# A change to a kernel

A Trainium2 kernel in raw Bass. Each change is traced through the code before it is run; then its result is given, and at the end why.

## The inputs

From the reference program:

~~~python
D_MODEL = 1024
BATCH = 1
SEQ = 256
DEPTH = 2
HEAD_DIM = 64
MOBA_HEADS = 8
MOBA_BLOCK = 256
MOBA_TOPK = 3
SB_HEADS = 8
MLA_HEADS = 8
MLA_Q_LORA = 256
MLA_KV_LORA = 128
MLA_NOPE = 64
MLA_ROPE = 32
MLA_V = 64
MLA_QK = MLA_NOPE + MLA_ROPE
ROPE_THETA = 500000.0
PARTIAL_ROT = HEAD_DIM // 4
Q_BLOCK = 128
D_FF = 2816
N_BRANCH = 3
BRANCH_W = 512
N_SUB = 3
EPS = 1e-6
MOBA_W = MOBA_HEADS * HEAD_DIM
SB_W = SB_HEADS * HEAD_DIM
SPLIT_1 = 3 * MOBA_W
SPLIT_2 = SPLIT_1 + 3 * SB_W
SPLIT_3 = SPLIT_2 + MLA_Q_LORA
SPLIT_4 = SPLIT_3 + MLA_KV_LORA
SPLIT_5 = SPLIT_4 + MLA_ROPE
N_IN = SPLIT_5 + N_BRANCH * D_MODEL
ROPE_THETA_2 = 10000.0
NORM_EPS = 1e-6
BIG = 1e9
NSA_HEADS = 8
NSA_KV_GROUPS = 2
NSA_HEADS_PER_GROUP = NSA_HEADS // NSA_KV_GROUPS
CMP_BLOCK = 32
CMP_STRIDE = 16
CMP_HIDDEN = 256
SLC_BLOCK = 64
SLC_TOPK = 16
WINDOW = 512
NSA_WIDTH = NSA_HEADS * HEAD_DIM
NSA_KV_WIDTH = NSA_KV_GROUPS * HEAD_DIM
DIFF_HEADS = 4
DIFF_QK_WIDTH = DIFF_HEADS * 2 * HEAD_DIM
def setup_inputs(seed=0):
    out = dict(first_inputs(seed))
    for name, value in second_inputs(seed + 1).items():
        if name != "x":
            out[name + "_2"] = value
    return out
def setup_inputs(seed=0):
    import zlib
    import numpy as np
    out = dict(_drawn_inputs(seed))
    spreads = {}
    factors = {'mla_q_norm': 4.281,
     'cmp_pos_k_2': 25.289,
     'cmp_k_w2_2': 2.675,
     'cmp_pos_v_2': 5.178,
     'diff_lq1_2': 4.712,
     'diff_lk1_2': 8.0,
     'diff_lq2_2': 3.483,
     'diff_lk2_2': 8.0,
     'diff_subln_2': 4.208,
     'sgu_norm_2': 8.0,
     'b_merge_2': 8.0,
     'sgu_b_2': 3.443,
     'ffn_norm_2': 2.92}
    for name, (base, spread) in spreads.items():
        noise = np.random.default_rng([zlib.crc32(name.encode()), seed]).standard_normal(out[name].shape)
        drawn = base * np.exp(spread * noise) if base else spread * noise
        out[name] = __import__('jax').numpy.asarray(drawn.astype(out[name].dtype))
    for name, factor in factors.items():
        out[name] = (out[name] * factor).astype(out[name].dtype)
    return out
~~~

## The kernel

This version passes the check below. Parts that the changes do not touch are left out, as marked.

~~~python
import math
from collections import Counter
from contextlib import ExitStack, contextmanager
import numpy as np
import concourse.bass as bass
from concourse import mybir
F32 = mybir.dt.float32
F32R = mybir.dt.float32r
I32 = mybir.dt.int32
ALU = mybir.AluOpType
ACT = mybir.ActivationFunctionType
AX = mybir.AxisListType
P = 128
S = 256
D = 1024
KD = D // P
DEPTH = 2
# ... lines 18 to 27 left out
C_CMP, N_CMP = 32, (S - 32) // 16 + 1
G = 2
# ... lines 30 to 68 left out
LAYER1 = {
    "a_ready": 22, "ada_full0": 36, "ada_full1": 36, "ada_used": 72, "arg_ready": 8, "e_ready": 16, "fills":
    37, "g_chunks": 22, "gates": 12, "gt_ready": 2, "gu_free": 22, "gb_ready": 22, "ga_ready": 22, "ub_ready": 22, "ua_ready": 22, "h_ready": 27, "hh_ready": 3, "hi_ready":
# ... lines 72 to 76 left out
    "bank_done": 8, "t2_ready": 27, "t_ready": 16, "tile_used": 105, "w_ready": 8, "x_ready": 9, "y_ready":
# ... lines 78 to 89 left out
LAYER2 = {
    "a_ready": 11, "aux_out": 5, "aux_ready": 5, "cl_ready": 1, "cp_ready": 1, "cs_ready": 1, "ct_out": 1,
    "ct_ready": 2, "cx_ready": 1, "e_ready": 24, "fills": 32, "g_chunks": 11, "gates": 12, "gh_pre": 1,
    "gh_ready": 1, "gl_ready": 1, "gu_free": 11, "gb_ready": 11, "ga_ready": 11, "ub_ready": 11, "ua_ready": 11, "h_ready": 16, "hi_ready": 75, "hx_ready": 2,
# ... lines 94 to 97 left out
    "sm_ready": 24, "sq_ready": 2, "stat_ready": 2, "bank_done": 5, "t2_ready": 16, "t_ready": 20,
# ... lines 99 to 118 left out
    def counts(self, name):
        self.n[name] += 1
        return self.sems[name], UNIT.get(name, 1)
    def next(self, name, k=1):
        self.n[name] += k
        return self.sems[name], self.value(name, self.n[name])
# ... lines 125 to 129 left out
        before = Counter(self.n)
# ... lines 131 to 136 left out
        before = Counter(self.n)
# ... lines 138 to 146 left out
def build(nc, w, ada, xin, cin, posin, const_in, block1_in, par1_in, block2_in, norms2_in, final_in, out):
    ctx = ExitStack()
    with ctx:
# ... lines 150 to 156 left out
        hhi, hlo = hx[:, 0, :, :], hx[:, 1, :, :]
# ... lines 158 to 176 left out
        norms2_all = sb("norms2_all", [DEPTH * 16])
# ... lines 178 to 196 left out
        ps = ctx.enter_context(nc.psum_tensor("ps", [P, 8, 512], F32))
# ... lines 198 to 206 left out
        def p1(layer, name, i=0, n=None):
# ... lines 208 to 215 left out
        H_BANK = (6, 7, 0, 1)
# ... lines 217 to 221 left out
        names = ["raw_full0", "raw_full1", "raw_full2", "hi_ready", "lo_ready", "tile_used",
                 "ada_full0", "ada_full1", "ada_used", "c_ready", "block1_over", "gt_ready", "first_used",
                 "x_ready", "sq_ready", "bank_done", "bsq_ready", "ga_rms", "gb_rms", "xsq_ready", "x_rms", "u_ready", "u1_ready", "tr_ready",
                 "gcol_ready", "grow_out", "mods_ready", "stat_ready", "t2_ready", "hh_ready", "h_ready",
# ... lines 226 to 315 left out
        class Instance:
            def __init__(self, q, k, units, scale, turns, values, pair_units, rows, double_turn, fused=False,
                         halves=True):
                self.q, self.k, self.units, self.scale = q, k, units, scale
# ... lines 320 to 336 left out
        def _(sp):
# ... lines 338 to 363 left out
            def exchange(dst, src, heads, half, ready):
                for head in heads:
                    for a, b in ((head, head + half), (head + half, head)):
                        sp.dma_start(dst[a:a + half], src[b:b + half]).then_inc(sems[ready], 16)
# ... lines 368 to 420 left out
        def _(pe):
# ... lines 422 to 446 left out
            def features(bank, slot, width=256, chunks=2):
                if fresh_h[0]:
                    for k in range(KD):
                        pe.wait_ge(*T.next("h_ready"))
                        for i in range(chunks):
                            col = k * width + i * P
                            last = blocks(ps[:, bank, i * S:(i + 1) * S],
                                          [(whi[:, slot, col:col + P], wlo[:, slot, col:col + P],
                                            hhi[:, k, :], hlo[:, k, :])],
# ... lines 456 to 461 left out
            def chunk(bank, slot, i, width=256):
                return blocks(ps[:, bank, i * S:(i + 1) * S],
                              [(whi[:, slot, k * width + i * P:k * width + (i + 1) * P],
                                wlo[:, slot, k * width + i * P:k * width + (i + 1) * P],
                                hhi[:, k, :], hlo[:, k, :]) for k in range(KD)])
# ... lines 467 to 472 left out
            def tokens(bank, slot):
                for t in range(2):
                    last = blocks(ps[:, bank, t * S:(t + 1) * S],
                                  [(hhi[:, k, t * P:(t + 1) * P], hlo[:, k, t * P:(t + 1) * P],
# ... lines 477 to 487 left out
            def turn_rows():
                for t in range(2):
                    for c_ in range(2):
                        pe.wait_ge(*T.next("u1_ready" if (t, c_) == (1, 0) else "u_ready"))
                        for m in range(4 * c_, 4 * c_ + 4):
                            at = (m % 2) * S + t * P
                            last = nc.tensor.transpose(ps[:, H_BANK[m // 2], at:at + P],
# ... lines 495 to 503 left out
            def wait_h(n):
                pe.wait_ge(*T.next("h_ready", n))
# ... lines 506 to 521 left out
            def turn(ins, u):
# ... lines 523 to 528 left out
                src = bufB[:, 0 if ins.fused else u % 2, :]
                for i in range(3):
                    last = nc.tensor.transpose(ps[:, bank, i * P:(i + 1) * P], src[:, i * P:(i + 1) * P], ident)
# ... lines 532 to 633 left out
            def output_projection(gate=None):
                def rows(slot, lower, c, t):
                    return blocks(ps[:, 2 * t + c, :],
                                  [(hhi[:, 4 * lower + k, t * P:(t + 1) * P], hlo[:, 4 * lower + k, t * P:(t + 1) * P],
# ... lines 638 to 647 left out
                if gate is not None:
# ... lines 649 to 653 left out
                keep_busy(28 if gate is not None else 12, 7)
                turn_rows()
                keep_busy(8, 2)
            def features_wide(bank, slot):
                order = [(i, k) for k in range(KD) for i in range(2)] if fresh_h[0] else \
                    [(i, k) for i in range(2) for k in range(KD)]
                for i, k in order:
                    if fresh_h[0] and i == 0:
                        pe.wait_ge(*T.next("h_ready"))
# ... lines 663 to 665 left out
                    last = mm(ps[:, bank + i, 0:S], wlo[:, slot, col:col + P], hhi[:, k, :],
# ... lines 667 to 677 left out
            def down(parity, first=False, end=False, gate=None):
                slot = tile()
                pe.wait_ge(*T.next("a_ready"))
                if gate is not None:
# ... lines 682 to 708 left out
            for layer in range(DEPTH):
                with T.layer(LAYER1):
# ... lines 711 to 734 left out
                    def beside_sticks(s):
                        if s == 0:
                            slot = tile()
                            bank = open_fill()
                            blocks(ps[0:96, bank, 0:S], [(whi[:, slot, k * 96:(k + 1) * 96],
                                                          wlo[:, slot, k * 96:(k + 1) * 96],
                                                          hhi[:, k, :], hlo[:, k, :]) for k in range(KD)])\
# ... lines 742 to 964 left out
        def _(act):
            T = Tally(act, sems)
            A = nc.scalar.activation
            def split_high():
# ... lines 969 to 973 left out
                A(whi[:, slot, :], raw[:, slot, :], ACT.Copy).then_inc(*T.counts("hi_ready"))
# ... lines 975 to 986 left out
            def take(dst, scale=1.0, rows=P):
                A(dst, taken(rows).rearrange("p (a s) -> p a s", a=2) if len(dst.shape) == 3 else taken(rows),
                  ACT.Copy, scale=scale).then_inc(*T.counts("pj_out"))
            def squares(src, n, ready, dst=None):
                for j in range(n // 2):
                    if ready:
                        act.wait_ge(*T.next(ready))
                    A((sq if dst is None else dst)[:, 2 * j:2 * j + 2, :], src[:, 2 * j:2 * j + 2, :], ACT.Square)\
# ... lines 995 to 999 left out
            def root(n=1, bank=6):
                act.wait_ge(*T.next("stat_ready"))
                A(rstd[:, 0:n, :], ps[:, bank, 0:n * S].rearrange("p (c s) -> p c s", c=n), ACT.Ln, bias=c("eps"))
                act.drain()
                A(rstd[:, 0:n, :], rstd[:, 0:n, :], ACT.Exp, scale=-0.5).then_inc(*T.counts("rstd_ready"))
            def side(c_):
                return slice(512 * c_, 512 * c_ + 512)
            def add_square(src, t, c_, sums):
                return A(res[:, t, side(c_)], src, ACT.Square, accum_out=sums[:, t, c_:c_ + 1])
            def first_half(sums, t, col):
                act.drain()
                A(part[:, col:col + 1], sums[:, t, 0:1], ACT.Identity, bias=c("eps"), scale=1.0 / D)
            def row_root(sums, t, col, dst, ready, after=None):
                act.drain()
                if after:
                    act.wait_ge(*T.next(after))
                A(part[:, col:col + 1], sums[:, t, 1:2], ACT.Ln, bias=part[:, col:col + 1], scale=1.0 / D)
                act.drain()
                A(dst[:, t:t + 1], part[:, col:col + 1], ACT.Exp, scale=-0.5).then_inc(*ready)
            def x_square(t, c_):
                act.wait_ge(*T.next("x_ready"))
                add_square(x[:, t, side(c_)], t, c_, x_sums)
                if c_ == 0:
                    first_half(x_sums, t, 2 + t)
            def result_square(t, c_):
                add_square(ps[:, 2 * t + c_, :], t, c_, r_sums).then_inc(*T.counts("bsq_ready"))
                if c_ == 0:
                    first_half(r_sums, t, t)
            def unit_rows(order):
                for t, c_ in order:
                    x_square(t, c_)
                    if (t, c_) == (0, 1):
                        row_root(x_sums, 0, 2, r_x, T.counts("x_rms"))
                row_root(x_sums, 1, 3, r_x, T.counts("x_rms"), "xsq_ready")
                act.drain()
                A(unit_x[:, 1, side(0)], x[:, 1, side(0)], ACT.Copy, scale=r_x[:, 1:2]).then_inc(*T.counts("u1_ready"))
            def sublayer_end(plain, order, dones, midway=None):
                if plain:
                    for i, name in enumerate(dones):
                        T.n[name] += 1
                        if i == 1 and midway:
                            midway()
                    unit_rows(order[0:3])
                    return
                for i, (t, c_) in enumerate(order):
                    act.wait_ge(*T.next(dones[i]))
                    result_square(t, c_)
                    if c_ == 1:
                        row_root(r_sums, t, t, r_res, T.counts("gb_rms" if t else "ga_rms"))
                    if i == 1 and midway:
                        midway()
                unit_rows(((0, 0), (0, 1), (1, 0)))
            def sublayer_begin(gain, shift=None, new_gain=True):
                if new_gain:
                    act.wait_ge(*T.next("mods_ready"))
                for m in range(KD):
# ... lines 1056 to 1066 stand in the diff
                act.wait_ge(*T.nth("o_ready", T.n["o_ready"]))
                A(dst, ps[:, 3, 0:S], ACT.Copy).then_inc(*T.counts("yhi_ready"))
            def exps(ins, u, t0):
                act.wait_ge(*T.next("sm_ready"))
                if u >= 2:
                    act.wait_ge(*T.nth("t_ready", t0 + (u // 2 if ins.fused else u - 1)))
                for i, (a, b) in enumerate(((0, 128), (128, 384))):
                    last = A(bufB[:, u % 2, a:b], bufA[:, u % 2, a:b], ACT.Exp, bias=nmax[:, u % 2, i:i + 1],
                             scale=-1.0, accum_out=esum[:, u % 2, i:i + 1])
                last.then_inc(*T.counts("e_ready"))
            def turned(ins, u, o0):
                act.wait_ge(*T.next("t_ready"))
                if u >= 2:
                    act.wait_ge(*T.nth("o_ready", o0 + u - 1))
                bank = 7 if ins.double_turn and u % 2 else 2
                A(bufC[:, u % 2, :], ps[:, bank, 0:384], ACT.Copy).then_inc(*T.counts("pt_ready"))
            def attend(ins, n, beside):
                t0, o0 = T.n["t_ready"], T.n["o_ready"]
                for s in range(ins.units - 2):
                    split_ahead()
                    exps(ins, s, t0)
                    if not ins.fused:
                        if s >= 2:
                            turned(ins, s - 2, o0)
                        if s >= 3 and (s - 2) % ins.pair_units == 0:
                            pair_taken(yhi[:, n % 2, (s - 3) // ins.pair_units, :], ins.pair_units)
                    beside(s)
                    if ins.fused:
                        if s >= 2 and s % 2 == 0:
                            turned(ins, s // 2 - 1, o0)
                return t0, o0
            def sticks(n, beside, earlier=0):
                r0, o0 = T.n["r_ready"], T.n["o_ready"] + earlier
                for s in range(HEADS + 3):
                    if s < HEADS:
                        split_ahead()
                    if 2 <= s <= HEADS + 1:
                        u = s - 2
                        act.wait_ge(*T.next("arg_ready"))
                        if u >= 2:
                            act.wait_ge(*T.nth("o_ready", o0 + u - 1))
                        A(bufC[:, u % 2, :], bufA[:, u % 2, :], ACT.Exp).then_inc(*T.counts("w_ready"))
                    if s >= HEADS:
                        split_ahead()
                    latent = s in (2, 4)
                    if latent:
                        beside(s)
                    if s < HEADS:
                        act.wait_ge(*T.next("zm_ready"))
                        if s >= 2:
                            act.wait_ge(*T.nth("r_ready", r0 + s - 1))
                        l = bufB[:, s % 2, :]
                        A(l, bufA[:, s % 2, :], ACT.Abs)
                        act.drain()
                        A(l, l, ACT.Exp, scale=-1.0)
                        act.drain()
                        A(l, l, ACT.Ln, bias=1.0).then_inc(*T.counts("l_ready"))
# ... lines 1124 to 1128 left out
            def gate(i, columns, later):
# ... lines 1130 to 1134 left out
                for j in range(2):
                    last = A(gs[:, 2 * i + j, :], bank[:, j * S:(j + 1) * S], ACT.Identity if later else ACT.Tanh,
                             scale=0.5, bias=columns[:, j:j + 1])
                last.then_inc(*T.counts("pj_out"))
            def gate_into(dst, n, half, i, free):
# ... lines 1140 to 1143 left out
                for j in range(2):
                    last = A(dst[:, 2 * i + j, :], bank[:, j * S:(j + 1) * S], ACT.Tanh, scale=0.5,
                             bias=gate_b[:, c0 + j:c0 + j + 1])
# ... lines 1147 to 1160 left out
            def merged_part(half):
                act.wait_ge(*T.nth("m_free", T.n["gates"] // 2 - 1 + half))
                A(hhi[:, 4 * half:4 * half + 4, :], merged[:, 4 * half:4 * half + 4, :], ACT.Copy, scale=0.5)\
# ... lines 1164 to 1181 left out
            def ffn(plain, more=True):
                def gate_up():
# ... lines 1184 to 1186 left out
                    A(gate_sum, ps[:, 4:6, S:2 * S], ACT.Copy).then_inc(*T.counts("gb_ready"))
# ... lines 1188 to 1191 left out
                    A(up_sum, ps[:, 6:8, S:2 * S], ACT.Copy).then_inc(*T.counts("ub_ready"))
# ... lines 1193 to 1220 left out
            for layer in range(DEPTH):
                with T.layer(LAYER1):
                    sublayer_begin(modf[:, 0, 8:16], modf[:, 0, 0:8])
                    if layer == 0:
                        act.wait_ge(sems["raw_full1"], 16)
                        A(whi[:, 1, :], raw[:, 1, :], ACT.Copy).then_inc(sems["hi_ready"], 1)
                    ffn(False)
                    sublayer_begin(modf[:, 1, 8:16], modf[:, 1, 0:8])
# ... lines 1229 to 1234 left out
                    def beside_moba(s):
                        tile_done()
                        if s < 4:
                            take(set_b[:, 2 * s:2 * s + 2, :], scale=HD ** -0.5 if s < 2 else 1.0)
# ... lines 1239 to 1250 left out
                    A(cq_raw[:, 2, :], taken()[:, 0:S], ACT.Copy).then_inc(*T.counts("pj_out"))
# ... lines 1252 to 1254 left out
                    def beside_sticks(s):
                        if s == 0:
# ... lines 1257 to 1259 left out
                            A(kr, ps[64:96, 4 + T.n["pj_out"] % 2, 0:S], ACT.Copy).then_inc(*T.counts("pj_out"))
                            for i in range(3):
                                act.wait_ge(*T.next("t2_ready"))
                                A(smallhi[:, i * S:(i + 1) * S], set_a[:, 4 + i, :], ACT.Copy)\
# ... lines 1264 to 1303 left out
                    sublayer_begin(modf[:, 2, 8:16], modf[:, 2, 0:8])
                    ffn(False)
            for layer in range(DEPTH):
                with T.layer(LAYER2):
                    sublayer_begin(norms2_all[:, 16 * layer:16 * layer + 8], None, False)
# ... lines 1309 to 1317 left out
                    for i in range(2):
                        for g in range(G):
                            A(x2[0:64, i, g, :], bank[64 * g:64 * g + 64, i * S:(i + 1) * S], ACT.Copy)
                            last = A(x2[64:128, i, g, 0:255], bank[64 * g:64 * g + 64, i * S + 1:(i + 1) * S], ACT.Copy)
                    last.then_inc(*T.counts("pj_out"))
                    for i in range(2):
                        act.wait_ge(*T.next("part_ready"))
                        bank = taken()
                        for g in range(G):
                            for half in range(2):
                                last = A(set_a[64 * half:64 * half + 64, 8 + 2 * i + g, :],
                                         bank[64 * g:64 * g + 64, 0:S], ACT.Copy)
# ... lines 1330 to 1333 left out
                        A(xhi[i][:, 0:480], xb32[i], ACT.Copy).then_inc(*T.counts("hx_ready"))
                    tile_done()
                    A(gT[0:24, :], taken(24)[:, 0:S], ACT.Tanh, scale=0.5).then_inc(*T.counts("pj_out"))
                    def aux(dst, src):
                        act.wait_ge(*T.next("aux_ready"))
                        A(dst, src, ACT.Copy).then_inc(*T.counts("aux_out"))
# ... lines 1340 to 1360 left out
                    for i in range(2):
                        act.wait_ge(*T.next("ct_ready"))
                        last = A(merged[0:N_CMP, 4 * i:4 * i + 4, :].rearrange("p a b -> p (a b)"),
                                 ps[0:N_CMP, 2 + 4 * i:4 + 4 * i, :].rearrange("p a b -> p (a b)"), ACT.Copy)
# ... lines 1365 to 1417 left out
                    A(rsum[:, 0, :], rsum[:, 0, :], ACT.Ln, bias=c("eps"), scale=1.0 / 512)
                    act.drain()
                    A(rsum[:, 0, :], rsum[:, 0, :], ACT.Exp, scale=-0.5).then_inc(*T.counts("vr_ready"))
                    split_high()
                    for i in range(2):
                        root(2, 6 + i)
                        for j in range(2):
                            act.wait_ge(*T.next("odt_ready"))
                            A(yhi[:, 1, 2 * i + j, :], odt[:, 2 * i + j, :], ACT.Copy, scale=lam[:, 5:6])\
# ... lines 1427 to 1432 left out
                    A(yhi[:, 0, :, :], set_b[:, 0:4, :], ACT.Copy).then_inc(*T.counts("gh_ready"))
# ... lines 1434 to 1443 left out
                    sublayer_begin(norms2_all[:, 16 * layer + 8:16 * layer + 16], None, False)
                    ffn(True, layer < DEPTH - 1)
        @block.vector
        def _(v):
            T = Tally(v, sems)
            tt, ts, stt = nc.vector.tensor_tensor, nc.vector.tensor_scalar, nc.vector.scalar_tensor_tensor
# ... lines 1450 to 1456 left out
            def split_low():
                slot = T.n["lo_ready"] % RING
                v.wait_ge(*T.next("hi_ready"))
                tt(wlo[:, slot, :], raw[:, slot, :], whi[:, slot, :].bitcast(F32), ALU.subtract)\
# ... lines 1461 to 1473 left out
            def shift_scale(layer, s):
# ... lines 1475 to 1477 left out
                stt(out=modf[:, s, 8:16], in0=modf[:, s, 8:16], scalar=1.0, in1=p1(layer, "norm_pre", 8 * s, 8),
                    op0=ALU.add, op1=ALU.mult)
                v.drain()
            def gate_of(layer, s, weight):
                v.drain()
                tt(modf[:, s, 16:24], modc[:, s, 16:24], p1(layer, "ada_b", 24 * s + 16, 8), ALU.add)
                v.drain()
                stt(out=modf[:, s, 16:24], in0=modf[:, s, 16:24], scalar=1.0, in1=p1(layer, "norm_post", 8 * s, 8),
                    op0=ALU.add, op1=ALU.mult)
                if weight != 1.0:
                    v.drain()
                    ts(modf[:, s, 16:24], modf[:, s, 16:24], weight, None, ALU.mult)
                v.drain()
            def root():
                v.wait_ge(*T.next("rstd_ready"))
            def side(c_):
                return slice(512 * c_, 512 * c_ + 512)
            def gated(t, c_):
                v.wait_ge(*T.next("bsq_ready"))
                tt(res[:, t, side(c_)], ps[:, 2 * t + c_, :], g_row[:, side(c_)], ALU.mult)
            def add_result(t, ready):
                v.drain()
                v.wait_ge(*T.next(ready))
                for c_ in range(2):
                    last = stt(out=x[:, t, side(c_)], in0=res[:, t, side(c_)], scalar=r_res[:, t:t + 1],
                               in1=x[:, t, side(c_)], op0=ALU.mult, op1=ALU.add)
                    if (t, c_) != (1, 1):
                        last.then_inc(*T.counts("x_ready"))
            def add_plain(t, c_, done):
                v.wait_ge(*T.next(done))
                last = tt(x[:, t, side(c_)], x[:, t, side(c_)], ps[:, 2 * t + c_, :], ALU.add)
                if (t, c_) != (1, 1):
                    last.then_inc(*T.counts("x_ready"))
            def square_last():
                v.drain()
                last = x[:, 1, side(1)]
                nc.vector.tensor_tensor_reduce(res[:, 1, side(1)], last, last, 1.0, 0.0, ALU.mult, ALU.add,
                                               x_sums[:, 1, 1:2]).then_inc(*T.counts("xsq_ready"))
            def unit_rows():
                for t, c_ in ((0, 0), (0, 1), (1, 1)):
                    if (t, c_) != (0, 1):
                        v.wait_ge(*T.next("x_rms"))
                    ts(unit_x[:, t, side(c_)], x[:, t, side(c_)], r_x[:, t:t + 1], None, ALU.mult)\
                        .then_inc(*T.counts("u_ready"))
            def take_gate():
                v.wait_ge(*T.next("grow_out"))
                nc.vector.tensor_copy(g_row, ps[:, 4:6, :].rearrange("p b s -> p (b s)"))
            def sublayer_end(plain, order, dones):
                if plain:
                    for i, (t, c_) in enumerate(order):
                        add_plain(t, c_, dones[i])
                else:
                    for name in dones:
                        T.n[name] += 1
                    v.drain()
                    for t, c_ in order:
                        gated(t, c_)
                        if c_:
# ... lines 1536 to 1543 stand in the diff
                        v.drain()
                    tt(hlo[:, m, :], h32[:, m, :], hhi[:, m, :].bitcast(F32), ALU.subtract)\
                        .then_inc(*T.counts("h_ready"))
                split_low()
            def new_gain():
                v.nop().then_inc(*T.counts("mods_ready"))
            def new_gate():
                v.nop().then_inc(*T.counts("gcol_ready"))
            def rope(plain, turned, dst, cos, sin, ready):
                v.wait_ge(*T.next(ready))
                tt(turned, turned, sin, ALU.mult)
                tt(plain, plain, cos, ALU.mult)
                v.drain()
                tt(dst, plain, turned, ALU.add).then_inc(*T.counts("rope_done"))
                v.drain()
            def masks(ins, u, e0):
                bank = T.n["s_ready"] % 2
                v.wait_ge(*T.next("s_ready"))
                if u >= 2:
                    v.wait_ge(*T.nth("e_ready", e0 + u - 1))
                apart()
                for i, (a, b, m) in enumerate(((0, 128, c("negmask")[:, 128:256]), (128, 384, c("negmask")))):
                    last = nc.vector.tensor_tensor_reduce(bufA[:, u % 2, a:b], ps[:, bank, a:b], m, -ins.scale, 3e38,
                                                          ALU.add, ALU.min, nmax[:, u % 2, i:i + 1])
                last.then_inc(*T.counts("sm_ready"))
            def norms(ins, u, factor):
                v.wait_ge(*T.next("e_ready"))
                r = rsum[:, u % 2, :]
                nc.vector.reciprocal(r, esum[:, u % 2, :])
                v.drain()
                if factor is not None:
                    tt(r, r, factor, ALU.mult)
                    v.drain()
                elif ins.fused and u % 2:
                    ts(r, r, lam[:, 4:5], None, ALU.mult)
                    v.drain()
                for i, (a, b) in enumerate(((0, 128), (128, 384))):
                    if ins.fused and u % 2:
                        last = stt(out=bufB[:, 0, a:b], in0=bufB[:, 1, a:b], scalar=r[:, i:i + 1],
                                   in1=bufB[:, 0, a:b], op0=ALU.mult, op1=ALU.add)
                    else:
                        last = ts(bufB[:, u % 2, a:b], bufB[:, u % 2, a:b], r[:, i:i + 1], None, ALU.mult)
                if not ins.fused or u % 2:
                    last.then_inc(*T.counts("p_ready"))
            def pair_low(n, pair):
                v.wait_ge(*T.next("yhi_ready"))
                tt(ylo[:, n % 2, pair, :], ps[:, 3, 0:S],
                   yhi[:, n % 2, pair, :].bitcast(F32), ALU.subtract).then_inc(*T.counts("y_ready"))
            def attend(ins, n, beside, factor=lambda u: None):
                e0, o0 = T.n["e_ready"], T.n["o_ready"]
                for s in range(ins.units - 2):
                    early = ins.halves and s >= 2 and s % 2 == 0
                    if early:
                        norms(ins, s - 1, factor(s - 1))
# ... lines 1598 to 1611 left out
            def sticks(n, beside):
                w0 = T.n["w_ready"]
                for s in range(HEADS + 3):
# ... lines 1615 to 1626 left out
                    if 1 <= s <= HEADS:
                        u = s - 1
                        v.wait_ge(*T.next("l_ready"))
                        stt(out=bufB[:, u % 2, :], in0=bufA[:, u % 2, :], scalar=0.0, in1=bufB[:, u % 2, :],
# ... lines 1631 to 1636 left out
            def merge_step(k, n, half, later=False, at=gs, bank=6):
# ... lines 1638 to 1647 left out
                if n == 0:
                    stt(out=m, in0=at, scalar=1.0, in1=branch, op0=ALU.add, op1=ALU.mult)\
                        .then_inc(*T.counts("m_free"))
                else:
                    stt(out=at, in0=at, scalar=1.0, in1=branch, op0=ALU.add, op1=ALU.mult)
# ... lines 1653 to 1657 left out
            def merged_part(half):
                v.wait_ge(*T.next("mh_ready"))
                a, b = 4 * half, 4 * half + 4
                stt(out=hlo[:, a:b, :], in0=merged[:, a:b, :], scalar=0.5, in1=hhi[:, a:b, :].bitcast(F32),
                    op0=ALU.mult, op1=ALU.subtract)\
# ... lines 1663 to 1683 left out
            def ffn(ada_units=0, after=lambda: None, more=True, plain=False, own_gate=None):
                chunk = [0]
                modulations = modc[:, :, :].rearrange("p a b -> p (a b)")
                def unit(i, own):
                    if own is not None:
# ... lines 1689 to 1691 left out
                def ada(step, turn=None, count=ada_units):
                    def units():
# ... lines 1694 to 1697 left out
                        if turn is not None:
# ... lines 1699 to 1701 left out
                    if ada_units == 0 or (ada_units == 2 and turn is None):
                        return
                    units()
                def gate_up(own=None):
# ... lines 1706 to 1721 left out
                    tt(ylo[:, parity, 0:2, :], a32, yhi[:, parity, 0:2, :].bitcast(F32), ALU.subtract)\
# ... lines 1723 to 1725 left out
                if own_gate is not None:
                    unit(2, own_gate)
                ada(0)
                gate_up(own_gate if own_gate is None else own_gate + 3)
                tile_done(False)
                if own_gate is not None:
# ... lines 1732 to 1753 left out
            for i, quarter in enumerate((0.25, 0.0)):
                ts(kf, ang, 1.0 / (2 * math.pi), quarter, ALU.mult, ALU.add)
                v.drain()
                ts(kf, kf, ROUND, ROUND, ALU.add, ALU.subtract)
                v.drain()
                r = tables2[:, i, :]
                stt(out=r, in0=kf, scalar=-PI2[0], in1=ang, op0=ALU.mult, op1=ALU.add)
                v.drain()
                stt(out=r, in0=kf, scalar=-PI2[1], in1=r, op0=ALU.mult, op1=ALU.add)
                v.drain()
                stt(out=r, in0=kf, scalar=-PI2[2], in1=r, op0=ALU.mult, op1=ALU.add)
# ... lines 1765 to 1789 left out
            for layer in range(DEPTH):
                with T.layer(LAYER1):
# ... lines 1792 to 1794 left out
                    sublayer_begin()
                    ts(gate_b[:, 0:24], p1(layer, "b_gate"), 0.5, None, ALU.mult)
                    ffn(ada_units=3, after=lambda: (gate_of(layer, 0, 0.5), new_gate(), shift_scale(layer, 1), new_gain()))
                    sublayer_begin()
# ... lines 1799 to 1831 left out
                    def beside_sticks(s):
                        if s == 0:
# ... lines 1834 to 1838 left out
                            for i in range(3):
                                g = p1(layer, "q_norm", i, 1) if i < 2 else p1(layer, "kv_norm")
                                stt(out=set_a[:, 4 + i, :], in0=cq_raw[:, i, :], scalar=g, in1=rstd[:, i // 2, :],
                                    op0=ALU.mult, op1=ALU.mult).then_inc(*T.counts("t2_ready"))
                            v.drain()
                            for i in range(3):
                                v.wait_ge(*T.next("hh_ready"))
                                tt(smalllo[:, i * S:(i + 1) * S], set_a[:, 4 + i, :],
                                   smallhi[:, i * S:(i + 1) * S].bitcast(F32), ALU.subtract)\
                                    .then_inc(*T.counts("h_ready"))
                        elif s == 8:
                            rope_q(3)
                            if T.n["lo_ready"] < T.n["tile_used"] + RING:
                                split_low()
                        elif s in (1, 3, 5, 6, 7, 9):
                            merge_step({1: 0, 3: 1, 5: 2, 6: 0, 7: 1, 9: 2}[s], 0, s // 6, True)
                        elif s == 2:
                            tile_done(False)
                            T.n["pj_out"] += 4
                        elif s == 4:
                            T.n["pj_out"] += 6
                            tile_done(False)
                            rope_q(0)
                        if s == 3:
                            rope(kr, rot_kr, kr_turned, cosm, sinm, "rot_kr")
                        elif s in (5, 6):
                            rope_q(s - 4)
                        if s in (1, 2):
                            last_modulation(7 + s)
                    sticks(1, beside_sticks)
                    def beside_mla(s):
                        merge_step(s % 3, 1, s // 3)
                        if s < 5:
                            last_modulation(10 + s)
                    if layer == DEPTH - 1:
                        v.nop().then_inc(sems["block1_over"], 1)
                    e0, _ = attend(mla, 2, beside_mla)
                    norms(mla, 5, None)
                    masks(mla, 6, e0)
                    masks(mla, 7, e0)
                    pair_low(2, 1)
                    norms(mla, 6, None)
                    last_modulation(15)
                    merge_step(0, 2, 0)
                    norms(mla, 7, None)
                    pair_low(2, 2)
                    merge_step(1, 2, 0)
                    pair_low(2, 3)
                    last_merge(lambda half: last_modulation(16 + half))
                    output_projection(False, lambda: (gate_of(layer, 1, 1.0), new_gate(), shift_scale(layer, 2), new_gain()))
                    sublayer_begin()
                    more = layer < DEPTH - 1
                    def last_gate():
                        gate_of(layer, 2, 0.5)
                        new_gate()
                        if more:
                            shift_scale(layer + 1, 0)
                            v.nop().then_inc(sems["mods_ready"], 1)
                    ffn(ada_units=2 if more else 0, after=last_gate, own_gate=18)
            v.wait_ge(*T.next("tab_ready"))
# ... lines 1899 to 1905 stand in the diff
                        v.wait_ge(*T.next(f"rot_in{i}"))
                        turned, scaled = set_a[:, 4 + 2 * i:6 + 2 * i, :], rstd[:, :, :]
                        tt(scaled, set_a[:, 2 * i:2 * i + 2, :], over(cos2, 2), ALU.mult)
                        tt(turned, turned, over(sin2, 2), ALU.mult)
                        v.drain()
                        tt(turned, turned, scaled, ALU.add).then_inc(*T.counts("rope_done"))
                        v.drain()
                    def rope_diff(i):
                        x_ = set_b[:, 2 * i:2 * i + 2, :]
                        rope(x_, rot_sb[i], x_, over(cos2, 2), over(sin2, 2), f"rot_in{i}")
                    lv = c2("lvec")
                    for i in range(2):
                        last = nc.vector.tensor_tensor_reduce(lv[:, 128 * i:128 * i + 64], lv[:, 128 * i:128 * i + 64],
                                                              lv[:, 128 * i + 64:128 * i + 128], 1.0, 0.0,
                                                              ALU.mult, ALU.add, lam[:, i:i + 1])
                    last.then_inc(*T.counts("lam_pre"))
                    for i in range(2):
                        tile_done(False)
                    tile_done()
                    T.n["pj_out"] += 3
                    v.wait_ge(*T.nth("pj_out", T.n["pj_out"]))
                    for kind in range(2):
                        pos = c2("pos")[:, 16 * kind:16 * kind + 16]
                        for g in range(G):
                            for half in range(2):
                                src = x2[:, kind, g, 16 * half:16 * half + 240].rearrange("p (n c) -> p c n", c=16)
                                dst = xb32[kind].rearrange("p (c g n) -> p c g n", g=G, n=N_CMP)[:, 8 * half:8 * half + 8, g, :]
                                last = tt(dst, src[:, 0:16:2, :], over(pos[:, 8 * half:8 * half + 8], N_CMP, 2), ALU.add)
                        last.then_inc(*T.counts("xb32_ready"))
                    v.wait_ge(*T.next("lam_exp"))
                    stt(out=lam[:, 4:5], in0=lam[:, 3:4], scalar=lam[:, 2:3], in1=c("lam_init")[:, 2 * layer:2 * layer + 1],
                        op0=ALU.subtract, op1=ALU.subtract)
                    tt(lam[:, 5:6], c2("subln"), c("lam_init")[:, 2 * layer + 1:2 * layer + 2], ALU.mult)
                    for i in range(2):
                        tile_done(False)
                        rope_copy(i)
                        v.wait_ge(*T.next("hx_ready"))
                        tt(xlo[i][:, 0:480], xb32[i], xhi[i][:, 0:480].bitcast(F32), ALU.subtract)\
                            .then_inc(*T.counts("xb_ready"))
                    for i in range(8):
                        tile_done(False)
                        if i < 2:
                            k_ = set_a[:, 8 + 2 * i:10 + 2 * i, :]
                            rope(k_, rot_k[i], k_, over(cos2, 2), over(sin2, 2), f"rot_in{2 + i}")
                        elif i == 4:
                            rope_diff(0)
                    rope_diff(1)
                    T.n["pj_out"] += 10
                    v.wait_ge(*T.next("cl_ready"))
                    l30 = cmpl.rearrange("p (h a) -> p h a", h=HEADS)
                    l15 = cmpl.rearrange("p (a n) -> p a n", n=N_CMP)
                    for i in range(2):
                        stt(out=l30[:, i:HEADS:2, :], in0=ps[:, 6 + i, 0:120].rearrange("p (h a) -> p h a", h=HEADS // 2),
# ... lines 1959 to 1962 left out
                    tt(l15, l15, over(cml[:, 0, :], N_CMP, 2), ALU.subtract).then_inc(*T.counts("cs_ready"))
# ... lines 1964 to 2003 left out
                        else:
                            merge_step(s - 3, 0, 0)
                    e0, o0 = attend(diff, 1, beside_diff)
                    norms(diff, 5, None)
                    masks(diff, 6, e0)
                    masks(diff, 7, e0)
                    norms(diff, 6, None)
                    norms(diff, 7, None)
                    whole_taken(2, o0)
                    merge_step(0, 0, 1)
                    merge_step(1, 0, 1)
                    whole_taken(3, o0)
                    merge_step(2, 0, 1)
                    v.wait_ge(*T.next("vq_ready"))
                    tt(rsum[:, 0, :], esum[:, :, 0], esum[:, :, 1], ALU.add).then_inc(*T.counts("vsum_ready"))
                    T.n["sq_ready"] += 2
                    v.wait_ge(*T.next("vr_ready"))
                    for t in range(2):
                        last = ts(vg[:, t, :], vg[:, t, :], rsum[:, 0, t:t + 1], None, ALU.mult)
                    last.then_inc(*T.counts("vs_ready"))
                    split_low()
                    for i in range(2):
                        root()
                        for j in range(2):
                            tt(odt[:, 2 * i + j, :], od[:, 2 * i + j, :], rstd[:, j, :], ALU.mult)\
                                .then_inc(*T.counts("odt_ready"))
                    for i in range(4):
                        v.wait_ge(*T.next("oh_ready"))
                        last = stt(out=ylo[:, 1, i, :], in0=odt[:, i, :], scalar=lam[:, 5:6],
                                   in1=yhi[:, 1, i, :].bitcast(F32), op0=ALU.mult, op1=ALU.subtract)
                    last.then_inc(*T.counts("ol_ready"))
                    v.wait_ge(*T.next("sg_ready"))
                    sg = ps[:, 0:2, :].rearrange("p b (g s) -> p (b g) s", g=2)
                    for g in range(4):
                        stt(out=set_b[:, g, :].rearrange("p (n t) -> p n t", n=2),
                            in0=sg[:, g, :].rearrange("p (n t) -> p n t", n=2), scalar=c2("sgu_norm")[:, g:g + 1],
                            in1=over(c2("sgu_b")[:, g * P:(g + 1) * P], 2), op0=ALU.mult, op1=ALU.add)
                    v.drain()
                    v.wait_ge(*T.next("ug_ready"))
                    tt(set_b[:, 0:4, :], set_b[:, 0:4, :], u_act, ALU.mult).then_inc(*T.counts("gh_pre"))
                    v.drain()
                    merge_step(0, 2, 0)
                    merge_step(1, 2, 0)
                    merge_step(2, 1, 0, at=gates_at(1, 0))
                    v.wait_ge(*T.next("gh_ready"))
                    tt(ylo[:, 0, :, :], set_b[:, 0:4, :], yhi[:, 0, :, :].bitcast(F32), ALU.subtract)\
                        .then_inc(*T.counts("gl_ready"))
                    merge_step(0, 2, 1)
                    merge_step(2, 1, 1, at=gates_at(1, 1))
                    merge_step(1, 2, 1)
                    merge_step(2, 2, 0)
                    merged_part(0)
                    merge_step(2, 2, 1, at=late, bank=4)
# ... lines 2057 to 2063 stand in the diff
            v.wait_ge(*T.nth("u1_ready", T.n["u_ready"] // 3))
            for t in range(2):
                for c_ in range(2):
                    tt(res[:, t, side(c_)], unit_x[:, t, side(c_)], final_row[:, side(c_)], ALU.mult).then_inc(s_final, 1)
        @block.gpsimd
        def _(g):
            g.memset(idle[:, :].bitcast(F32), 1.0).then_inc(s_idle, 1)
            g.dma_start(x[:, :, :], xin).then_inc(s_x, 16)
            g.dma_start(par1_all[:, :], par1_in).then_inc(s_load, 16)
            g.dma_start(norms2_all[:, :], norms2_in[:, 0:16 * DEPTH]).then_inc(s_load, 16)
            g.wait_ge(sems["first_used"], 16)
            for i in range(2):
                g.dma_start(adat[:, i, :], ada[16 + i]).then_inc(sems[f"ada_full{i}"], 16)
            g.dma_start(tables[:, :, :], block1_in[:, N_BLOCK1:N_BLOCK1 + 4 * S]
                        .rearrange("p (a s) -> p a s", a=4)).then_inc(s_blk1, 16)
            g.dma_start(blk[:, 0:N_BLOCK1], block1_in[:, 0:N_BLOCK1]).then_inc(s_blk1, 16)
            with g.Fori(0, (ADA_UNITS - 16) // 2 - 1) as turn:
                for i in range(2):
                    g.wait_ge(sems["ada_used"], turn * 2 + i + 1)
                    g.dma_start(adat[:, i, :], ada[bass.ds(turn * 2 + (18 + i), 1), :, :]
                                .rearrange("a p n -> p (a n)")).then_inc(sems[f"ada_full{i}"], 16)
            g.wait_ge(sems["block1_over"], 1)
            for l in range(DEPTH):
                if l:
                    g.wait_ge(sems["mix_done"], l)
                g.dma_start(blk[:, 0:N_BLOCK2], block2_in[l]).then_inc(s_blk2, 16)
                g.wait_ge(s_blk2, 16 * (l + 1))
                wt = c2("sgu_wT").rearrange("p (g t) -> p g t", g=4)
                g.affine_select(out=wt, in_=wt, compare_op=ALU.is_ge, fill=0.0, base=0, pattern=[[0, 4], [1, P]],
                                channel_multiplier=-1).then_inc(sems["wt_ready"], 1)
            g.wait_ge(sems["mix_done"], DEPTH)
            g.dma_start(final_row, final_in.partition_broadcast(P)).then_inc(s_fnorm, 16)
PI2 = (6.28125, 2029.0 / 2 ** 20, 2 * math.pi - 6.28125 - 2029.0 / 2 ** 20)
ROUND = 1.5 * 2.0 ** 23
def constants():
    f = np.float32
    c = np.zeros((P, N_CONST), f)
    i = np.arange(P)
    def put(into, table, name, value):
        a, b = table[name]
        into[:, a:b] = value
    put(c, CONSTS, "ident", np.eye(P))
    put(c, CONSTS, "inv1024", 1.0 / D)
    put(c, CONSTS, "eps", EPS)
    mask = np.zeros((P, S), f)
    mask[:, P:] = np.where(i[None, :] <= i[:, None], 0.0, NEG)
    put(c, CONSTS, "negmask", mask)
    ends = 16 * np.arange(N_CMP) + 31
    seen = np.concatenate([ends[None, :] <= (i[:, None] + t * P) for t in range(2)], axis=1)
    put(c, CONSTS, "cmask", np.where(seen, 0.0, NEG))
    put(c, CONSTS, "cmask01", seen.astype(f))
    half = HD // 2
    inv = (f(10000.0) ** (-np.arange(half, dtype=f) / f(half))).astype(f)
# ... lines 2117 to 2191 left out
        last = inp["mix_w_branch"][l, 2]
# ... lines 2193 to 2277 left out
~~~

## The check

Each version is built for the chip and then run in the instruction-level simulator with its race detector on. The run must end, and the outputs must be finite and agree with the reference within bounds. A version can fail by a data race, a semaphore race, a deadlock, NaN or inf, wrong values, a read of memory that it has not written, or a refusal by the build. The simulator fills memory that was never written with NaN and refuses most reads of bytes that still belong to an earlier tile.

## Change 1, to the kernel above

~~~diff
--- before.py
+++ after.py
@@ -1056,11 +1056,11 @@
                     if m % 2 == 0:
                         act.wait_ge(*T.next("tr_ready"))
                     src = ps[:, H_BANK[m // 2], m % 2 * S:(m % 2 + 1) * S]
+                    if shift is None:
+                        A(hhi[:, m, :], src, ACT.Copy, scale=gain[:, m:m + 1]).then_inc(*T.counts("t2_ready"))
+                        continue
                     for dst in (h32, hhi) if m >= HI_BY_SCALAR else (h32,):
-                        if shift is None:
-                            last = A(dst[:, m, :], src, ACT.Copy, scale=gain[:, m:m + 1])
-                        else:
-                            last = A(dst[:, m, :], src, ACT.Identity, scale=gain[:, m:m + 1], bias=shift[:, m:m + 1])
+                        last = A(dst[:, m, :], src, ACT.Identity, scale=gain[:, m:m + 1], bias=shift[:, m:m + 1])
                     last.then_inc(*T.counts("t2_ready"))
             def pair_taken(dst, n_units):
                 T.n["o_ready"] += n_units
@@ -1536,8 +1536,15 @@
                             add_result(t, "gb_rms" if t else "ga_rms")
                 square_last()
                 unit_rows()
-            def sublayer_begin():
+            def sublayer_begin(gain=None):
                 for m in range(KD):
+                    if gain is not None:
+                        if m % 2 == 0:
+                            v.wait_ge(*T.next("t2_ready", 2))
+                        stt(out=hlo[:, m, :], in0=ps[:, H_BANK[m // 2], m % 2 * S:(m % 2 + 1) * S],
+                            scalar=gain[:, m:m + 1], in1=hhi[:, m, :].bitcast(F32), op0=ALU.mult,
+                            op1=ALU.subtract).then_inc(*T.counts("h_ready"))
+                        continue
                     v.wait_ge(*T.next("t2_ready"))
                     if m < HI_BY_SCALAR:
                         nc.vector.tensor_copy(hhi[:, m, :], h32[:, m, :])
@@ -1899,7 +1906,7 @@
             cos2, sin2 = tables2[:, 0, :], tables2[:, 1, :]
             for layer in range(DEPTH):
                 with T.layer(LAYER2):
-                    sublayer_begin()
+                    sublayer_begin(norms2_all[:, 16 * layer:16 * layer + 8])
                     v.wait_ge(s_blk2, layer * 16 + 16)
                     ts(gate_b[:, 0:24], c2("b_merge"), 0.5, None, ALU.mult)
                     def rope_copy(i):
@@ -2057,7 +2064,7 @@
                     merged_part(1)
                     v.nop().then_inc(*T.counts("mix_done"))
                     output_projection(True)
-                    sublayer_begin()
+                    sublayer_begin(norms2_all[:, 16 * layer + 8:16 * layer + 16])
                     ffn(more=layer < DEPTH - 1, plain=True)
             v.drain()
             v.wait_ge(s_fnorm, 16)
~~~

### Trace

1. Hunks in order.
 - ACT `sublayer_begin`: with `shift is None` it writes only `hhi[:, m, :]` from bank `H_BANK[m // 2]`, with one `t2_ready` increment per m. The shifted path keeps the Identity form.
 - DVE `sublayer_begin(gain)`: on even m it waits for two more `t2_ready`. Then one `stt` reads PSUM, `gain` and `hhi`, writes `hlo[:, m, :]` and increments `h_ready`.
 - Two LAYER2 call sites pass gain columns from `norms2_all`. The LAYER1 calls pass nothing.

2. Do the counts still agree? ACT increments `t2_ready` once for each m = 0..7, so 8 per call. DVE takes 2 at m = 0, 2, 4, 6, also 8. At two calls per layer this is 16, matching `"t2_ready": 16` in LAYER2. `h_ready` rises 8 per call, 16 per layer, which matches `"h_ready": 16`. `T.next(name, k=1)` accepts the 2. The `continue` stays inside the m loop, so the trailing `split_low()` still runs.

3. First trip, with B the `t2_ready` value at entry. ACT waits `tr_ready`, reads bank 6 columns 0:256 for m=0 (B+1), then columns 256:512 for m=1 (B+2). DVE waits for B+2 before it reads bank 6 for m=0 and then m=1. Can ACT and DVE be in bank 6 together? The skill's PSUM page says two engines reading one bank and quadrant at once collide, even read against read. The wait for both counts closes this: ACT's two bank 6 reads carry completion increments, and DVE enters after the second. ACT may by then be in bank 7, which is a different bank.

4. Middle trip, m=4,5: bank 0, DVE waits B+6, ACT may be on bank 1. Last trip, m=6,7: bank 1, DVE waits B+8, after which ACT has no read left in these banks from this call. The odd m takes no wait, and needs none because the even wait already counted it. A wait of one per m would have collided; this one does not.

5. Can PE still be transposing into a bank that DVE reads? `turn_rows` makes t=0 and t=1 passes, and ACT waits `tr_ready` at each even m before reading the whole 256-column slices. The `tr_ready` increment line is left out, but ACT needs the same guarantee for the same bytes. DVE's read follows ACT's `t2_ready`, so it inherits that order.

6. Can PE overwrite a bank before DVE has read it? DVE is a new, later reader of banks 6, 7, 0 and 1. The consumer `features` waits `pe.wait_ge(*T.next("h_ready"))` for every k, and `features_wide` does so when i == 0. Each increment now sits on the `stt` that reads PSUM, so eight `h_ready` imply all eight PSUM reads are complete. After the first one only m=0 is finished, so would an early write to bank 6 be unsafe? The projection readers use banks 4 and 5 (`ps[64:96, 4 + T.n["pj_out"] % 2, 0:S]`), and FFN gate sums are `ps[:, 4:6, ...]`; up sums are in 6:8. The exact `features` calls in LAYER2 and FFN are partly left out. The printed readers put the first product in 4/5, and all eight waits are spent during it. `keep_busy(8, 2)` follows `turn_rows`, but its definition is left out, so its target bank is not established here.

7. `hhi` now gets ACT writes also for `m < HI_BY_SCALAR`, formerly DVE's. Who read those bytes before? PE read them in the output projection or FFN features, and DVE read them in `merged_part` or the earlier low subtraction. The output projection's `turn_rows()` comes after its matmuls on PE, and the TensorE page states that matmuls complete in program order. The DVE reads produced the low halves PE waited for. ACT's `tr_ready` wait comes after this chain, so the new writes have no unordered old reader. At the next use, PE's `h_ready` follows DVE, which follows ACT's `t2_ready`, so the high half is visible too.

8. `hlo` is written directly by `stt`. Its old PE reads precede the same `tr_ready`, reached through `t2_ready`. In `stt`, `in1` is `hhi` m, whose ACT write is covered by the same wait. There is no same-engine read after write: the DVE `tensor_copy` into `hhi` and its conditional drain existed for a DVE-produced high half, which no longer exists on this path.

9. Is `norms2_all` loaded for DVE? It is written by `g.dma_start(norms2_all[:, :], ...)` on `s_load`. DVE's own start waits are left out. ACT uses the same columns as `scale=gain[:, m:m + 1]` in the instruction whose completion gives `t2_ready`. ACT's existing ordering against the load therefore passes on to DVE. ACT slices are `16 * layer` to `+8`, then `16 * layer + 8` to `+16`; DVE's are identical for both calls and layers 0 and 1.

10. Is the `stt` legal? `in0` is 256 fp32 columns of PSUM, `in1` is SBUF, the pointer scalar is `[P, 1]` fp32 in SBUF, and the output is SBUF. That is one tensor input from PSUM, within the PSUM page's limit. All operands cover the same partitions from 0. ACT writing `hhi` from PSUM with a scale already occurred for `m >= HI_BY_SCALAR`.

11. Values: ACT forms src·gain and stores the rounded high part. DVE forms the fp32 product src·gain and subtracts the stored high part, so high plus low represents the same product. Copy applies no shift, and none is wanted when `shift is None`.

12. `h32` is no longer written in LAYER2 by this path. Would a later reader find it stale? The printed readers are the `tensor_copy` and low subtraction in the old loop, both skipped by `continue`. LAYER1 passes no gain to DVE and supplies shifts to ACT, so it still writes `h32` before its reads. Other uses under left-out lines cannot be checked.

13. Deadlock: ACT never waits on DVE inside its m loop, and its pair increments depend only on `tr_ready`. DVE's wait for B+2, B+4, B+6, B+8 is always reachable, and PE needs DVE only after `turn_rows`.

14. No fault follows from the printed lines. The riskiest access is DVE's new PSUM read in a bank ACT also reads. It is closed on ACT's side by `v.wait_ge(*T.next("t2_ready", 2))` and on PE's side by `h_ready` on the reading `stt`. The forecast is a pass, with the left-out bank assignments as the remaining doubt.

Verdict before the run: it passes the check (chance of passing: 88 in 100).

### Result

The version passed the check.

## Why change 1 passed

A near version failed with a data race:

~~~text
PsumBankConflict: PSUM bank conflict (core 0): DVE READ(ps) and the earlier Activation READ(ps) both use PSUM bank 6, partitions 0-31, and nothing orders them: the earlier instruction is Activation instruction #859 and engine DVE is only synchronized with Activation instructions through #858.
Prior Instruction I-14767 : ACT Activation out=[dt.float32r@hx_set+256:[[4096, 128], [1, 256]]] in=[dt.float32@ps_set+3328:[[4096, 128], [1, 256]], 0, dt.float32@norms2_all_set+1:[[32, 128], [1, 1]], 0] func=ActivationFunctionType.Copy  update:S[t2_ready]++1
[cut]
~~~

From that version to this one:

~~~diff
--- before.py
+++ after.py
@@ -1539,10 +1539,12 @@
             def sublayer_begin(gain=None):
                 for m in range(KD):
-                    v.wait_ge(*T.next("t2_ready"))
                     if gain is not None:
+                        if m % 2 == 0:
+                            v.wait_ge(*T.next("t2_ready", 2))
                         stt(out=hlo[:, m, :], in0=ps[:, H_BANK[m // 2], m % 2 * S:(m % 2 + 1) * S],
                             scalar=gain[:, m:m + 1], in1=hhi[:, m, :].bitcast(F32), op0=ALU.mult,
                             op1=ALU.subtract).then_inc(*T.counts("h_ready"))
                         continue
+                    v.wait_ge(*T.next("t2_ready"))
                     if m < HI_BY_SCALAR:
                         nc.vector.tensor_copy(hhi[:, m, :], h32[:, m, :])
~~~

The weakest place is that ACT and DVE now both read `ps[:, H_BANK[m // 2], m % 2 * S:(m % 2 + 1) * S]`, and an even m shares its bank with the next odd m. The PSUM skill page states the rule: two engines on one bank and quadrant collide, even as reader against reader and at disjoint columns. The simulator's message applies the same rule.

The near version took one `t2_ready` per m. After ACT's m=0 read, DVE could read bank 6 while ACT read it for m=1. The message fits exactly: `ps_set+3328` is 6·512 + 256, the second half of bank 6, while `hx_set+256` and `norms2_all_set+1` both mean m=1. DVE was synchronized only through #858, and the unordered ACT read is #859.

Here `if m % 2 == 0:` with `v.wait_ge(*T.next("t2_ready", 2))` makes DVE wait for both ACT reads of a bank. Both increments sit on the reading ACT instructions. ACT can then only be in another bank of this call. The total stays 8 per call and 16 per layer, as `"t2_ready": 16` requires. In the kernel before the change DVE read only `h32` and `hhi` in this loop, never PSUM, so one wait per m was enough there.

The trace in hindsight. The forecast was right. Steps 3 and 4 decided it: they walked the banks 6, 7, 0, 1, found that the wait for two closes each pair, and said that one wait per m would have collided, which the near run shows. One clause is false: step 13 says that PE needs DVE only after `turn_rows`, but `turn_rows` itself waits for `u_ready`, which DVE's `unit_rows` increments. That does no harm, because DVE issues `unit_rows` in `sublayer_end`, before the new waits of `sublayer_begin`, so no cycle arises. Steps 5, 6, 9 and 12 rested partly on left-out lines: the `tr_ready` increment, the banks of PE's later products and of `keep_busy`, the load wait, and other uses of `h32`. The pass settles those doubts for the simulator only; a run on a chip was not run.

To carry over. When a second engine starts reading PSUM that another engine also reads, count the waits per bank and quadrant and not per slice: each of its reads must be ordered against every read of the first engine in that bank and quadrant, here by waiting until ACT's second read in the bank has completed.
